# A change to a kernel

A Trainium2 kernel in raw Bass. Each change is traced through the code before it is run; then its result is given, and at the end why.

## The inputs

From the reference program:

~~~python
D_MODEL = 1024
BATCH = 1
SEQ = 512
DEPTH = 1
DEC_BATCH = 8
DEC_SEQ = 8
PAST_LEN = 4096
PAGE_SIZE = 128
HG_HEADS = 8
HG_DK = D_MODEL // HG_HEADS
HG_DV = HG_DK
HG_WIDTH = HG_HEADS * HG_DK
HG_CHUNK = 32
NSA_HEADS = 16
NSA_HD = D_MODEL // NSA_HEADS
NSA_KV_HEADS = 4
NSA_GROUP = NSA_HEADS // NSA_KV_HEADS
NSA_WIDTH = NSA_HEADS * NSA_HD
KV_WIDTH = NSA_KV_HEADS * NSA_HD
N_NSA_BRANCH = 3
CMP_BLOCK = 32
SEL_BLOCK = 64
SEL_TOPK = 8
WINDOW = 512
Q_BLOCK = 128
SEL_Q_BLOCK = 64
FORCE_BONUS = 1.0e4
ATT_SCALE = NSA_HD ** -0.5
N_BRANCH = 2
D_FF = 2816
CONV_W = 3
EPS = 1e-6
NEG = -1e30
IN_SPLITS = (HG_WIDTH,) * 4 + (NSA_WIDTH,) + (KV_WIDTH,) * 6 + (NSA_HEADS * N_NSA_BRANCH, N_BRANCH * D_MODEL)
IN_COLS = sum(IN_SPLITS)
IN_OFFSETS = [int(o) for o in np.cumsum(IN_SPLITS)[:-1]]
kernel_name = 'hybrid_hgrn2_nsa_convffn_step'
_drawn_inputs = setup_inputs
def setup_inputs(seed: int = 0) -> dict:
    key = jax.random.key(seed)
    ks = jax.random.split(key, 24)
    f32 = jnp.float32
    n_pages = PAST_LEN // PAGE_SIZE
    n_used = DEC_BATCH * n_pages
    n_pool = (5 * n_used + 3) // 4
    wb = min(WINDOW, PAST_LEN)
    nrm = lambda k, shape, s: jax.random.normal(k, shape, f32) * s
    page_table = jax.random.permutation(ks[0], n_pool)[:n_used].reshape(DEC_BATCH, n_pages).astype(jnp.int32)
    return {
        'x_prompt': nrm(ks[1], (BATCH, SEQ, D_MODEL), 1.0),
        'x_sample': nrm(ks[2], (DEC_BATCH, DEC_SEQ, D_MODEL), 1.0),
        'cache_cmp_kv': nrm(ks[3], (DEPTH, n_pool, PAGE_SIZE, 2, NSA_KV_HEADS, NSA_HD), 1.0),
        'cache_sel_kv': nrm(ks[4], (DEPTH, n_pool, PAGE_SIZE, 2, NSA_KV_HEADS, NSA_HD), 1.0),
        'page_table': page_table,
        'state_win_kv': nrm(ks[5], (DEPTH, DEC_BATCH, wb, 2, NSA_KV_HEADS, NSA_HD), 1.0),
        'state_hgrn': nrm(ks[6], (DEPTH, DEC_BATCH, HG_HEADS, HG_DK, HG_DV), 0.5),
        'state_conv': nrm(ks[7], (DEPTH, DEC_BATCH, CONV_W - 1, 2 * D_FF), 1.0),
        'w_in': nrm(ks[8], (DEPTH, D_MODEL, IN_COLS), D_MODEL ** -0.5),
        'hg_lb_logits': nrm(ks[9], (DEPTH + 1, HG_WIDTH), 0.1),
        'hg_norm_g': 1.0 + nrm(ks[10], (DEPTH, HG_DV), 0.05),
        'w_out': nrm(ks[11], (DEPTH, D_MODEL, D_MODEL), D_MODEL ** -0.5),
        'w_up': nrm(ks[12], (DEPTH, D_MODEL, 2 * D_FF), D_MODEL ** -0.5),
        'conv_w': nrm(ks[13], (DEPTH, CONV_W, 2 * D_FF), 0.5),
        'conv_b': nrm(ks[14], (DEPTH, 2 * D_FF), 0.01),
        'w_down': nrm(ks[15], (DEPTH, D_FF, D_MODEL), D_FF ** -0.5),
        'g_pre_mix': 1.0 + nrm(ks[16], (DEPTH, D_MODEL), 0.05),
        'g_post_mix': 1.0 + nrm(ks[17], (DEPTH, D_MODEL), 0.05),
        'g_pre_ffn': 1.0 + nrm(ks[18], (DEPTH, D_MODEL), 0.05),
        'g_post_ffn': 1.0 + nrm(ks[19], (DEPTH, D_MODEL), 0.05),
    }
def setup_inputs(seed=0):
    import zlib
    import numpy as np
    out = dict(_drawn_inputs(seed))
    spreads = {}
    factors = {'conv_b': 6.082}
    for name, (base, spread) in spreads.items():
        noise = np.random.default_rng([zlib.crc32(name.encode()), seed]).standard_normal(out[name].shape)
        drawn = base * np.exp(spread * noise) if base else spread * noise
        out[name] = __import__('jax').numpy.asarray(drawn.astype(out[name].dtype))
    for name, factor in factors.items():
        out[name] = (out[name] * factor).astype(out[name].dtype)
    return out
~~~

## The kernel

This version passes the check below. Parts that the changes do not touch are left out, as marked.

~~~python
import numpy as np
import concourse.bass as bass
from concourse import mybir
from contextlib import ExitStack
F32 = mybir.dt.float32
BF16 = mybir.dt.bfloat16
U32 = mybir.dt.uint32
I32 = mybir.dt.int32
ALU = mybir.AluOpType
ACT = mybir.ActivationFunctionType
AX = mybir.AxisListType
P = 128
D = 1024
T = 512
SB = 8
ST = 8
S = SB * ST
# ... lines 18 to 20 left out
PT = T // P
TT = PT + 1
# ... lines 23 to 27 left out
NH, G, R, HD = 16, 4, 4, 64
KV = G * HD
BR = 3
CB = 32
PB = T // CB
NPG = 32
SELB = 64
NSB = NPG * P // SELB
WIN = 512
# ... lines 37 to 41 left out
SCALE = HD ** -0.5
WB = 256
O_HQ, O_HF, O_HI, O_HG, O_NQ, O_KV = 0, D, 2 * D, 3 * D, 4 * D, 5 * D
O_NG = O_KV + 6 * KV
O_MG = O_NG + NH * BR
C_KS, C_VS, C_KW, C_VW = 2 * KV, 3 * KV, 4 * KV, 5 * KV
NSLOT = 4
U_KV = 4 * HH
U_KT = U_KV + 15
# ... lines 51 to 59 left out
B_WO = B_MG + 8
B_UP = B_WO + 4
B_DN = B_UP + NF
DN_T = [(0, 4), (4, 4), (8, 4), (12, 4), (16, 4), (20, 2)]
# ... lines 64 to 70 stand in the diff
def wait(eng, semaphore, value):
    if value > 0:
        eng.wait_ge(semaphore, value)
def build(nc, x_p, x_s, cache_c, cache_s, ptab, win_kv, st_hg, st_cv, w_in, lb_lg, hg_g, w_out, w_up,
# ... lines 75 to 77 left out
    with ctx:
        def sb(name, shape, dt=F32):
            return ctx.enter_context(nc.sbuf_tensor(name, shape, dt))
        def sem(name):
            return ctx.enter_context(nc.semaphore(name))
        ident = sb("ident", [P, P])
        identb = sb("identb", [P, P], BF16)
        ones = sb("ones", [P, P])
        zerob = sb("zerob", [P, P], BF16)
        penf = sb("penf", [P, P])
        penb = sb("penb", [P, P], BF16)
        hmask = sb("hmask", [P, P])
# ... lines 90 to 94 left out
        avm = sb("avm", [P, PT, R, CB])
# ... lines 96 to 119 left out
        gateq = sb("gateq", [P, SB, BR])
# ... lines 121 to 125 left out
        est = sb("est", [P, 2, 32])
# ... lines 127 to 130 left out
        def view(n, start=None):
            a = at[0] if start is None else start
            at[0] = a + n
            assert at[0] <= M, (at[0], M)
            return mem[:, a:a + n]
# ... lines 136 to 140 left out
        cmt = view(SB * 2 * KV).rearrange("p (b c) -> p b c", c=2 * KV)
        a_kvt = at[0]
        kvt = view(TT * 6 * KV).rearrange("p (i c) -> p i c", c=6 * KV)
        a_r = at[0]
        CROW = 4 * 2 * KV
# ... lines 146 to 149 left out
        qb, gb, eb, rb, fb, xb = [[view(N) for _ in range(2)] for _ in range(6)]
        vt = [view(TT * P).rearrange("p (i c) -> p i c", c=P) for _ in range(2)]
        vm = [view(CPT * P).rearrange("p (c v) -> p c v", v=P) for _ in range(PT)]
# ... lines 153 to 157 left out
        dec = [view(NCH + SB) for _ in range(2)]
        st = view((NCH + 1) * P).rearrange("p (c v) -> p c v", v=P)
        s0s = [view(SB * P).rearrange("p (b v) -> p b v", v=P) for _ in range(2)]
        s1s = view(SB * P).rearrange("p (b v) -> p b v", v=P)
        at[0] = a_h
        xt = [view(D) for _ in range(TT)]
        xn = [view(D) for _ in range(2)]
# ... lines 165 to 173 left out
        vcz = view(G * R * HD).rearrange("p (g r d) -> p g r d", g=G, r=R)
        a_d = at[0]
        nqT = view(KD * N).rearrange("p (k n) -> p k n", n=N)
        pr = [[view(T) for _ in range(2)] for _ in range(2)] + [[view(T), scanm[:, 0:T]]]
        pT = [[view(T).rearrange("p (j t) -> p j t", t=P) for _ in range(2)] for _ in range(2)]
        pcw = view(NH * PB).rearrange("p (h c) -> p h c", c=PB)
        pcm = view(NH * CB).rearrange("p (h c) -> p h c", c=CB)
        pcT = [view(T).rearrange("p (g t) -> p g t", t=P), avm.rearrange("p i r c -> p (i r c)").rearrange("p (g t) -> p g t", t=P)]
        at[0] = a_d
        SELW = NPG * P + S
        SCW = SELW + WIN + S
        sc = [view(SCW), None]
        nr = NSLOT * KD * WB // (PGC * KV)
        ering = [wring[:, s * PGC * KV:(s + 1) * PGC * KV].rearrange("p (g c) -> p g c", c=KV)
                 for s in [(B_MG % NSLOT * (nr // NSLOT) + i) % nr for i in range(nr)]]
        ering += [view(PGC * KV).rearrange("p (g c) -> p g c", c=KV) for _ in range(NKR + NVR - len(ering))]
        kTs = [[view(PGC * P) for _ in range(2)] for _ in range(2)]
        kTs.append([avm[:, :, :, :].rearrange("p i r c -> p (i r c)"), scanm[:, 0:PGC * P]])
        KB = (0, 1, 5)
        pTs = [view(PGC * P).rearrange("p (j q) -> p j q", q=P)]
        kring, vring = ering[0:NKR], ering[NKR:]
        sc[1] = view(SCW, a_kvt)
        osb = view(SB * HD).rearrange("p (b d) -> p b d", b=SB)
        kcs = view(2 * P).rearrange("p (g n) -> p g n", g=2)
# ... lines 198 to 204 stand in the diff
        a_x1 = a_kvt - SB * 2 * KV
        at[0] = a_x1
        x1 = view(TT * D).rearrange("p (i c) -> p i c", c=D)
        gqm, gqf = view(D), view(D)
        a_f = at[0]
        xr = [view(D) for _ in range(2)]
        hn = [view(D) for _ in range(2)]
        assert at[0] <= a_r
        at[0] = a_r + KD * N
        mgb = [view(N) for _ in range(2)]
        junk2 = view(D)
        wtail = view(D)
        mgb += [view(N) for _ in range(2)]
# ... lines 218 to 223 left out
        ext = [[view(EXT) for _ in range(2)] for _ in range(2)]
        CVW = EXT - 2
        cva = [[view(EXT) for _ in range(2)] for _ in range(2)]
        sge = [view(EXT) for _ in range(2)]
        cog = [view(2 * (2 + 2 * SB)) for _ in range(2)]
# ... lines 229 to 244 left out
        ps = ctx.enter_context(nc.psum_tensor("ps", [P, 8, 512], F32))
# ... lines 246 to 321 left out
        pg_g = [sem(f"pg_g{i}") for i in range(NKR)]
        pg_v = [sem(f"pg_v{i}") for i in range(NVR)]
        ek_ok = sem("ek_ok")
        ekT_ok = sem("ekT_ok")
# ... lines 326 to 334 stand in the diff
        eo_ok = sem("eo_ok")
        c1_ok = sem("c1_ok")
        c2_ok = sem("c2_ok")
        c3_ok = sem("c3_ok")
        c4_ok = sem("c4_ok")
        c5_ok = sem("c5_ok")
        c6_ok = sem("c6_ok")
        c7_ok = sem("c7_ok")
# ... lines 343 to 348 stand in the diff
        mge_ok = sem("mge_ok")
        mp = sem("mp")
        m0p = sem("m0p")
# ... lines 352 to 385 left out
        def wcols(b):
# ... lines 387 to 394 left out
            if b < B_NG:
                gp, rp = divmod(b - B_NQ, 2)
                o = O_NQ + 512 * gp + P * rp
                v4 = s.rearrange("p (k r e d) -> p k r e d", r=2, e=2, d=HD)
                return [(v4[:, :, r, e, :], w_in3[:, :, o + R * HD * e + r * HD:o + R * HD * e + (r + 1) * HD])
# ... lines 400 to 451 left out
        def n1_parts(v):
            return v[:, 0:NPR], v[:, NPR:NHF].rearrange("p (b t) -> p b t", t=ST)
        def hist(j, x):
# ... lines 455 to 461 stand in the diff
        NQ = NU // PT
        TLAG, VLAG = 2, 3
        NP = 5
        PIECES = [[(2 * 512 * k, 1024)] for k in range(4)] + [[(NPG * P, S), (SELW, WIN + S)]]
        def lands(ring, pages, window):
            n = []
            for kq in range(SB * (NPC + 1)):
                n.append((n[kq - ring] if kq >= ring else 0) + 16 * (pages if kq % (NPC + 1) < NPC else window))
            return n
        kland, gland = lands(NKR, PGC - len(K_POOL), 1), lands(NKR, len(K_POOL), 0)
        vland = lands(NVR, PGC, 1)
        def v_used(kq):
            bb, cc = divmod(kq - NVR, NPC + 1)
            return NC * bb + cc + 1
# ... lines 476 to 478 left out
        def _(sp):
# ... lines 480 to 488 left out
            for k, a in enumerate((g_pm, g_pf)):
# ... lines 490 to 504 left out
            for h in range(NH):
                sp.dma_start(gateq[h * ST:(h + 1) * ST, :, :],
                             gate_d.rearrange("(b t) c -> t b c", t=ST)[:, :, h * BR:(h + 1) * BR]).then_inc(gq_in, 16)
            def e_load(kq, what, pages):
                b, c = divmod(kq, NPC + 1)
                ring, sems = ((kring, pg_k), (vring, pg_v))[what]
                slot, signal = ring[kq % len(ring)], sems[kq % len(ring)]
                if c == NPC:
# ... lines 513 to 528 left out
            for s in range(NC * SB + LAG):
# ... lines 530 to 536 left out
                if 0 <= b < SB and c <= NPC:
                    kq = b * (NPC + 1) + c
                    if kq >= NVR:
                        sp.wait_ge(epv_ok, v_used(kq))
                    e_load(kq, 1, list(range(PGC)))
                for n in range(NKR // 2):
                    if s == NC * SB - 3 + 2 * n:
                        sp.wait_ge(ek_ok, 2 * (SB * (NPC + 1) - NKR + 2 * n + 2))
                        weights(B_MG + n)
            sp.wait_ge(epv_ok, NC * SB)
            weights(B_MG + NKR // 2)
            sp.wait_ge(eo_ok, SB)
# ... lines 549 to 571 left out
        def _(pool):
# ... lines 573 to 672 left out
            pool.wait_ge(es_ok, NC * SB)
            for q in range(KD - 1):
# ... lines 675 to 679 left out
                g.tensor_tensor(s1m[q % 2], a21, a22, ALU.add).then_inc(ms_ok, 1)
# ... lines 681 to 686 left out
            def sums_w(j):
# ... lines 688 to 692 left out
                g.tensor_tensor(s1w[j % 2], a21, a22, ALU.add).then_inc(sw_s, 1)
# ... lines 694 to 720 left out
        def _(act):
            a = nc.scalar
            n_a = [0]
            def link(ins):
                ins.then_inc(a_dn, 1)
                n_a[0] += 1
                act.wait_ge(a_dn, n_a[0])
# ... lines 728 to 758 left out
            def h_v(h):
# ... lines 760 to 763 left out
                a.activation(vt[h % 2][0:S, PT, :], ps[0:S, b0 + 1, 0:P], ACT.Copy).then_inc(vt_ok, 1)
# ... lines 765 to 770 left out
            def h_ktok(h):
# ... lines 772 to 774 left out
                a.activation(ktok_s[0:S, :], ps[0:S, 6, 0:P], ACT.Copy).then_inc(ktok_ok, 1)
# ... lines 776 to 824 left out
            for k, (op, os) in enumerate(((cmp_p, cmp_s), (sel_p, sel_s), (win_p, None))):
                c0 = 2 * KV * k
                act.dma_start(op[0, 0].rearrange("(i p) h g d -> p i (h g d)", p=P), kvt[:, 0:PT, c0:c0 + 2 * KV]).then_inc(kvo_out, 16)
                if os is not None:
                    act.dma_start(os[0].rearrange("b t h g d -> (b t) (h g d)"), kvt[0:S, PT, c0:c0 + 2 * KV]).then_inc(kvo_out, 16)
            for b in range(SB):
                act.dma_start(win_s[0, b, WIN - ST:WIN].rearrange("w h g d -> w (h g d)"),
                              kvt[b * ST:(b + 1) * ST, PT, C_KW:C_KW + 2 * KV]).then_inc(kvo_out, 16)
            act.wait_ge(ohg_ok, HH)
            act.wait_ge(hgo_out, 32 * HH)
            for u in range(U_KT, U_CM):
                br, gp = divmod(u - U_KT, 2)
                unit(u)
                a.activation(kT[:, br, gp, 0:T], ps[:, 2 * (u % 2), :], ACT.Copy)
                a.activation(kT[:, br, gp, T:N], ps[:, 2 * (u % 2) + 1, 0:S], ACT.Copy).then_inc(kT_ok, 1)
            for u in range(U_NQ, U_NG):
                unit(u)
                a.activation(halves(nqT[:, u - U_NQ, :]), pu(u), ACT.Copy, scale=SCALE).then_inc(nq_ok, 1)
# ... lines 843 to 849 left out
            def c_evac(i):
# ... lines 851 to 853 left out
                a.activation(pcT[i % 2], ps[:, 7, :].rearrange("p (g t) -> p g t", t=P), ACT.Copy).then_inc(cpT_ok, 1)
            c_exp(0)
            for n in range(NU + TLAG):
# ... lines 857 to 865 left out
                if m >= 0:
# ... lines 867 to 871 left out
                    a.activation(pT[m % 2][0][:, 0:i + 1, :], ps[:, 4, 0:(i + 1) * P].rearrange("p (j t) -> p j t", t=P),
                                 ACT.Copy).then_inc(pT_ok[0], 1)
                if n % NQ == NQ - 3 and n < NU - 3:
                    c_exp(n // NQ + 1)
            def e_c2(b):
                act.wait_ge(c1_ok, b + 1)
# ... lines 878 to 889 stand in the diff
                        act.wait_ge(enm_ok, b + 1)
                    for q, (o, n) in enumerate(PIECES[k]):
# ... lines 892 to 899 stand in the diff
            e_c2(0)
            e_c5(0)
            e_c7(0)
            for s in range(NC * SB + LAG):
                b, c = divmod(s, NC)
                if b < SB and c <= NPC:
                    kq = b * (NPC + 1) + c
                    if kq >= 3:
                        bb, cc = divmod(kq - 3, NPC + 1)
                        act.wait_ge(es_ok, NC * bb + cc + 1)
                    for gp in range(2):
                        act.wait_ge(ek_ok, 2 * kq + gp + 1)
                        a.activation(kTs[kq % 3][gp], ps[:, KB[(2 * kq + gp) % 3], :], ACT.Copy).then_inc(ekT_ok, 1)
                m = s - LAG
                if m >= 0:
                    bb, cc = divmod(m, NC)
                    act.wait_ge(et_ok, m + 1)
                    wait(act, epv_ok, m - 1)
                    src = ps[:, 4, :].rearrange("p (j q) -> p j q", q=P)
                    if cc < NC - 1:
                        ins = a.activation(pTs[m % 2], src, ACT.Copy)
                    else:
                        ins = a.activation(pTs[m % 2][0:S, 0:2, :], src[0:S, 0:2, :], ACT.Copy)
                    ins.then_inc(epT_ok, 1)
                for x in range(2):
                    if s == NC * SB + 6 + 2 * x:
                        act.wait_ge(m0p, x + 1)
                        a.activation(halves(mgb[x]), ps[:, 2 * x:2 * x + 2, 0:NHF], ACT.Sigmoid).then_inc(mge0_ok, 1)
                if b + 1 < SB:
                    if c == 1:
                        e_c2(b + 1)
                    if c == 4:
                        e_c5(b + 1)
                    if c == 7:
                        e_c7(b + 1)
                if 1 <= c < 5 and 0 < b <= SB:
                    e_exp(b - 1, [c - 1] if c < 4 else [3, 4])
            for q in range(KD - 1):
                m0, m1 = mgb[2 * ((q + 1) % 2):2 * ((q + 1) % 2) + 2]
                act.wait_ge(mp, 7 * q + 1)
                wait(act, mg_v, 5 * (q - 1) + 2)
                a.activation(p1b, ps[:, 0, 0:NHF], ACT.Copy).then_inc(mg_a, 1)
# ... lines 942 to 949 left out
            for i in range(TT):
# ... lines 951 to 956 left out
                else:
                    a.activation(wtail[0:S, 0:512], ps[0:S, 2 * w, :], ACT.Copy)
                    link(a.activation(wtail[0:S, 512:D], ps[64:64 + S, 2 * w, :], ACT.Copy))
# ... lines 960 to 965 left out
            for x in range(2):
                for y in range(2):
                    a.activation(ext[x][y][:, 0:2], ones[:, 0:2], ACT.Copy, scale=0.0)
            def f_out(j):
                act.wait_ge(cot_ok, j + 1)
                a.activation(cvo.rearrange("p (a c) -> p a c", a=2)[:, :, j * P:(j + 1) * P],
                             ps[0:NCO, 6 + j % 2, 0:2 * P].rearrange("p (a c) -> p a c", a=2), ACT.Copy).then_inc(cvo_ok, 1)
# ... lines 973 to 980 left out
            for j in range(NF):
# ... lines 982 to 984 left out
                for x in range(2):
                    es = ext[j % 2][x][:, EXS:EXT].rearrange("p (b t) -> p b t", t=ST + 2)
                    a.activation(es[:, :, 0:2], hist(j, x).rearrange("p (b w) -> p b w", w=2), ACT.Copy)
                act.wait_ge(pp, 7 * j + 1)
                a.activation(e0[:, 2:2 + NHF], ps[:, 0, 0:NHF], ACT.Copy).then_inc(up_a, 1)
# ... lines 990 to 993 left out
                a.activation(e0[:, 2:2 + NHF], ps[:, 0, 0:NHF], ACT.Copy).then_inc(up_a, 1)
# ... lines 995 to 1004 left out
            for h in range(2):
                for i in range(TT):
                    n = TR[i]
                    bank = (TT * h + i) % 8
# ... lines 1009 to 1016 left out
                    elif h == 0:
                        a.activation(junk3[0:n, 0:512], ps[0:n, bank, :], ACT.Square, accum_out=st_ss[0:n, 0, i:i + 1])
                        a.activation(fo[0:n, i, :], ps[0:n, bank, :], ACT.Copy).then_inc(fo_ok, 1)
                    else:
                        a.activation(junk3[0:n, 0:512], ps[0:n, bank, :], ACT.Square, accum_out=st_ss[0:n, 3, i:i + 1]).then_inc(fo_ok, 1)
# ... lines 1022 to 1025 left out
        def _(dve):
# ... lines 1027 to 1031 left out
            def link(ins):
                mark(ins)
                dve.wait_ge(v_dn, n_v[0])
# ... lines 1035 to 1096 left out
            def rowsum(n):
                for _ in range(n):
# ... lines 1099 to 1108 left out
                    else:
                        link(ins)
                        link(v.tensor_tensor(acc[:, 0:4 * KV], acc[:, 0:4 * KV], acc[:, 4 * KV:8 * KV], ALU.add))
                        v.tensor_tensor(cmt[:, b, :], acc[:, 0:2 * KV], acc[:, 2 * KV:4 * KV], ALU.add).then_inc(cg_used, 1)
# ... lines 1113 to 1228 left out
            def c_probs(i):
                dve.wait_ge(cex_ok, i + 1)
                link(v.tensor_tensor(pcw, pcw, cm01[:, i:i + 1, :].to_broadcast([P, NH, PB]), ALU.mult))
                link(v.tensor_reduce(cst1[:, 1, :], pcw, AX.X, ALU.add))
# ... lines 1233 to 1237 left out
            def heads_out(m):
                i, gp, r, _ = STEPS[m]
# ... lines 1240 to 1247 left out
            for n in range(NU + VLAG + 1):
# ... lines 1249 to 1257 left out
                if 0 <= m < NU:
                    i, gp, r, br = STEPS[m]
# ... lines 1260 to 1263 left out
                    v.tensor_scalar(w, w, ssm[:, m % 4, 0:1], gv[:, i, 8 * gp + r, 1 + br:2 + br], ALU.mult, ALU.mult).then_inc(pn_ok[0], 1)
# ... lines 1265 to 1274 left out
            def e_c4(b):
                dve.wait_ge(c3_ok, b + 1)
                v.tensor_reduce(cst2[:, 0:1], cbank[:, 256:384], AX.X, ALU.max, negate=True).then_inc(c4_ok, 1)
            def e_c6(b):
                dve.wait_ge(c5_ok, b + 1)
# ... lines 1280 to 1286 stand in the diff
                q = G * ST
                dve.wait_ge(c7_ok, b + 1)
                dve.wait_ge(c10_ok, b + 1)
                wait(dve, c9_ok, b)
                v.memset(imp[0:q, NSB:NSB + 1], BONUS)
                v.tensor_copy(imp[0:q, 1:NSB], cbank[0:q, 1:NSB])
                link(v.tensor_scalar(imp[0:q, 0:1], cbank[0:q, 0:1], BONUS, None, ALU.add))
                link(v.max(out=est[0:q, 0, 24:32], in_=imp[0:q, :]))
                link(v.match_replace(out=imr[0:q, :], in_to_replace=est[0:q, 0, 24:32], in_values=imp[0:q, :], imm_value=-1.0))
                link(v.tensor_tensor(pen32[0:q, :], imr[0:q, :], imp[0:q, :], ALU.is_equal))
                v.tensor_scalar(pen32[0:q, :], pen32[0:q, :], NEG, None, ALU.mult).then_inc(c8_ok, 1)
            def e_c10(b):
# ... lines 1299 to 1315 stand in the diff
            dve.wait_ge(kvo_out, 16 * (5 + SB))
            dve.wait_ge(gq_in, 16 * NH)
            e_c4(0)
            e_c6(0)
            e_c8(0)
            e_c10(0)
            for s in range(NC * SB + LAG + 1):
                b, c = divmod(s, NC)
                w = sc[b % 2]
                m = s - LAG - 1
                if m >= 0 and m % NC == NC - 1:
                    e_out(m // NC)
                if s == NC * SB + 8:
                    dve.wait_ge(et_ok, NC * (SB - 1))
                    link(v.tensor_tensor(mtw[0], b12, b11, ALU.subtract))
                if s == NC * SB + 9:
                    v.tensor_tensor(mtw[1], b22, mtw[0], ALU.subtract).then_inc(mt_ok, 1)
                if s == NC * SB + 10:
                    v.tensor_tensor(mtw[2], b22, b12, ALU.subtract)
                    dve.wait_ge(mt_ok, 1)
                if s == NC * SB + 11:
                    v.tensor_tensor(mtw[3], b21, mtw[1], ALU.subtract).then_inc(mt_ok, 1)
                if b < SB:
                    x = est[:, b % 2, :]
                    dve.wait_ge(es_ok, s + 1)
                    if b >= 2:
                        dve.wait_ge(et_ok, s - 2 * NC + 1)
                    dve.wait_ge(v_dn, n_v[0])
                    bank = ps[:, 2 + s % 2, :]
                    if c < NPC:
                        link(v.tensor_tensor(w[:, c * 512:(c + 1) * 512].rearrange("p (s k) -> p s k", k=SELB),
                                             bank.rearrange("p (s k) -> p s k", k=SELB),
                                             penq[b % 2][:, 8 * c:8 * c + 8].unsqueeze(2).to_broadcast([P, 8, SELB]), ALU.add))
                        v.tensor_reduce(x[:, c:c + 1], w[:, c * 512:(c + 1) * 512], AX.X, ALU.max).then_inc(esc_ok, 1)
                    elif c == NPC:
                        v.tensor_tensor(w[:, SELW:SELW + ST], bank[:, 0:ST], pen8[:, 1, :], ALU.add)
                        link(v.tensor_copy(w[:, SELW + ST:SELW + WIN], bank[:, ST:WIN]))
                        v.tensor_reduce(x[:, 10:11], w[:, SELW:SELW + WIN], AX.X, ALU.max).then_inc(esc_ok, 1)
                    else:
                        mark(v.tensor_tensor(w[:, NPG * P:SELW], bank[:, 0:S], pnew[:, b, :], ALU.add))
                        link(v.tensor_tensor(w[:, SELW + WIN:SCW], bank[:, S:2 * S], pnew[:, b, :], ALU.add))
                        mark(v.tensor_reduce(x[:, 8:9], w[:, NPG * P:SELW], AX.X, ALU.max))
                        v.tensor_reduce(x[:, 11:12], w[:, SELW + WIN:SCW], AX.X, ALU.max).then_inc(esc_ok, 1)
                        dve.wait_ge(esc_ok, s + 1)
                        v.tensor_reduce(x[:, 12:13], x[:, 0:9], AX.X, ALU.max, negate=True)
# ... lines 1361 to 1382 stand in the diff
                v.tensor_copy(onsa[:, :, T:N].rearrange("p k (b t) -> p b k t", t=ST),
                              cbank.rearrange("p (b k t) -> p b k t", k=KD, t=ST)).then_inc(ons_ok, 1)
            def merged(q, x):
# ... lines 1386 to 1395 left out
                else:
# ... lines 1397 to 1400 left out
                    v.tensor_tensor(ohg[:, j, :], ohg[:, j, :], m, ALU.add).then_inc(u_hT, 1)
            for q in range(KD - 1):
# ... lines 1403 to 1407 left out
                v.tensor_tensor(u2, p1b, p6, ALU.add).then_inc(mg_v, 1)
# ... lines 1409 to 1413 left out
                v.tensor_tensor(u3, p1b, p6, ALU.add).then_inc(mg_v, 1)
                dve.wait_ge(mg_v, 5 * q + 2)
                v.tensor_tensor(c22, u3, p5, ALU.add).then_inc(mg_v, 1)
                dve.wait_ge(mp, 7 * q + 6)
                v.tensor_tensor(u3, u3, p4, ALU.add).then_inc(mg_v, 1)
# ... lines 1419 to 1421 left out
                v.tensor_tensor(u2, u2, p5, ALU.add).then_inc(mg_v, 1)
            merged(KD - 1, 0)
            dve.wait_ge(par_in, 16 * 6)
            for i in range(TT + 1):
                if i < TT:
# ... lines 1427 to 1435 left out
                    v.tensor_tensor(x1[0:n, i, :], hv, xr[i % 2][0:n], ALU.add).then_inc(x1_ok, 1)
# ... lines 1437 to 1455 left out
            for j in range(NF):
# ... lines 1457 to 1469 left out
                v.tensor_tensor(u3, p1, p6, ALU.add).then_inc(up_v, 1)
# ... lines 1471 to 1476 left out
                v.tensor_tensor(u3, u3, p4, ALU.add).then_inc(up_v, 1)
# ... lines 1478 to 1493 left out
            def half_sums(i):
                n = TR[i]
                dve.wait_ge(fo_ok, TT + i + 1)
                v.tensor_tensor(st_ss[0:n, 3, i:i + 1], st_ss[0:n, 3, i:i + 1], st_ss[0:n, 0, i:i + 1], ALU.add).then_inc(ssum_ok, 1)
# ... lines 1498 to 1513 left out
        def _(pe):
# ... lines 1515 to 1577 left out
            t.transpose(ps[:, 4, 0:33], prow[:, :], ident[0:33, 0:33]).then_inc(econst, 1)
# ... lines 1579 to 1595 left out
            def h_keys(h):
# ... lines 1597 to 1601 left out
                t.transpose(ps[0:S, 6, 0:P], e[:, T:N], ident[:, :]).then_inc(ktr_ok, 1)
# ... lines 1603 to 1621 left out
            def h_out(h):
# ... lines 1623 to 1625 left out
                for i in range(PT):
                    pe.wait_ge(st_ok, 5 * h + i + 1)
                    t.matmul(ps[:, 7, i * P:(i + 1) * P], vv[:, i, :], att[:, i, :], start=True, stop=False,
                             skip_group_check=True)
# ... lines 1630 to 1683 left out
            for u in range(U_KT, U_CM):
                br, gp = divmod(u - U_KT, 2)
# ... lines 1686 to 1724 left out
            def c_transposes(i):
                pe.wait_ge(cpr_ok, i + 1)
                for g in range(G):
                    mm = t.transpose(ps[:, 7, g * P:(g + 1) * P], pcm[:, g * R:(g + 1) * R, :].rearrange("p r c -> p (r c)"), ident[:, :])
                mm.then_inc(cpt_ok, 1)
            def values(m):
                i, gp, r, br = STEPS[m]
                outs = [(e, 2 * gp + e, ps[64 * e:64 * e + 64, 6, 0:P]) for e in range(2)]
                if br == 0:
                    pe.wait_ge(cpT_ok, i + 1)
                    wait(pe, on_ok, m // 2)
                    for _, g, out in outs:
                        t.matmul(out, vcz[:, g, r, :], pcT[i % 2][:, g, :], start=True, stop=False, skip_group_check=True)
                pe.wait_ge(pT_ok[0], m + 1)
                pe.wait_ge(pT_ok[1], m + 1)
                for j in range(i + 1):
                    for e, g, out in outs:
                        c0 = (C_VS, C_VW)[br] + g * HD
                        mm = t.matmul(out, kvt[:, j, c0:c0 + HD], pT[m % 2][e][:, j, :], start=False,
                                      stop=(br == 1 and j == i), skip_group_check=True)
                mm.then_inc(pv_ok, 1)
            def masked_scores(n):
                i, gp, r, br = STEPS[n]
# ... lines 1748 to 1750 left out
                for e in range(2):
                    t.matmul(ps[:, b + e, i * P:w], identb[:, :], penb[:, :], start=True, stop=False, skip_group_check=True)
                for e in range(2):
                    mm = t.matmul(ps[:, b + e, 0:w], nqT[64 * e:64 * e + 64, 4 * gp + r, i * P:w], kT[64 * e:64 * e + 64, br, gp, 0:w],
                                  start=False, stop=True, skip_group_check=True)
# ... lines 1756 to 1761 left out
            for n in range(NU + VLAG):
# ... lines 1763 to 1765 left out
                if 0 <= m < NU:
# ... lines 1767 to 1769 left out
                    for e in range(2):
                        pe.wait_ge(pn_ok[e], m + 1)
                        wait(pe, pT_ok[e], m)
                        for j in range(i + 1):
                            mm = t.transpose(ps[:, 4 + e, j * P:(j + 1) * P], pr[m % 3][e][:, j * P:(j + 1) * P], ident[:, :])
                        mm.then_inc(t_ok, 1)
                if n >= VLAG:
                    values(n - VLAG)
                if n % NQ == NQ - 4 and n < NU - 4:
                    c_scores(n // NQ + 1)
            def e_c1(b):
                wait(pe, pq_ok, b)
                for gp in range(2):
                    mm = t.transpose(cbank[:, gp * P:(gp + 1) * P], cmt[:, b, gp * P:(gp + 1) * P], ident[:, :])
# ... lines 1784 to 1820 stand in the diff
                b, c = divmod(n, NC)
                kq = b * (NPC + 1) + c
                wait(pe, esc_ok, n - 1)
                for gp in range(2):
                    out = ps[64 * gp:64 * gp + 64, 2 + n % 2, :]
                    if c <= NPC:
                        pe.wait_ge(ekT_ok, 2 * kq + gp + 1)
                        mm = t.matmul(out, qbd[:, b, gp, :], kTs[kq % 3][gp], start=True, stop=True)
                    else:
                        for br in range(2):
                            mm = t.matmul(out[:, br * S:(br + 1) * S], qbd[:, b, gp, :], kT[:, br, gp, T:N], start=True, stop=True)
# ... lines 1832 to 1834 left out
            def gate0(x):
                w = wslot[B_MG % NSLOT].rearrange("p (k c) -> p k c", c=WB)
                if x == 0:
                    weights(B_MG)
                    pe.wait_ge(ekT_ok, 2 * SB * (NPC + 1))
                    pe.wait_ge(esc_ok, NC * SB)
# ... lines 1841 to 1850 left out
            for s in range(NC * SB + LAG):
                b, c = divmod(s, NC)
                m = s - LAG
                bb, cc = divmod(m, NC)
                keys = b < SB and c <= NPC
                kq = b * (NPC + 1) + c
                if keys:
                    pe.wait_ge(pg_k[kq % NKR], kland[kq])
                    pe.wait_ge(pg_g[kq % NKR], gland[kq])
                    for gp in range(2):
                        wait(pe, ekT_ok, 2 * kq + gp - 2)
                        bank = KB[(2 * kq + gp) % 3]
                        for j in range(PGC):
# ... lines 1864 to 1870 stand in the diff
                        for j in range(PGC):
                            mm = t.transpose(ps[:, 4, j * P:(j + 1) * P], sc[bb % 2][:, o + j * P:o + (j + 1) * P], ident[:, :])
                    else:
                        for j, o in enumerate((NPG * P, SELW + WIN)):
                            mm = t.transpose(ps[0:S, 4, j * P:(j + 1) * P], sc[bb % 2][:, o:o + S], ident[:, :])
                    mm.then_inc(et_ok, 1)
                if m >= 1:
                    e_values(m - 1)
                for x in range(2):
                    if s == NC * SB + 4 + 2 * x:
                        gate0(x)
                if 0 < s <= NC * SB:
                    scores(s - 1)
                if b + 1 < SB:
                    if c == 1:
# ... lines 1886 to 1894 stand in the diff
                pe.wait_ge(eo_ok, SB)
                heads = ident[:, :].rearrange("p (k e t) -> p k e t", e=2, t=ST)
                for b in range(SB):
                    for e in range(2):
                        mm = t.matmul(ps[64 * e:64 * e + 64, 7, b * S:(b + 1) * S], osb[:, b, :], heads[:, :, e, :], start=True, stop=True)
                mm.then_inc(sw_ok, 1)
            def product(bank, lhs, rhs, first, count):
                for k in range(KD // 2):
                    mm = t.matmul(ps[:, bank, 0:NHF], lhs[:, k, :], rhs[:, k, :], start=(first and k == 0),
                                  stop=(k == KD // 2 - 1), skip_group_check=True)
# ... lines 1905 to 1933 left out
            def cin():
                pe.wait_ge(cvi_in, 16)
                pe.wait_ge(hT_ok, TT + PT - 1)
                for j in range(NF):
                    for x in range(2):
                        mm = t.transpose(hist(j, x), cvi[:, x * FF + j * P:x * FF + (j + 1) * P], ident[0:2 * SB, 0:2 * SB])
                mm.then_inc(cin_ok, 1)
            for idx, (what, i) in enumerate(WSEQ):
# ... lines 1942 to 2002 left out
            for h in range(2):
                if h == 1:
                    pe.wait_ge(cvo_ok, NF)
                for q, (k0, nk) in enumerate(DN_T):
# ... lines 2007 to 2012 left out
                    for k, i in steps:
# ... lines 2014 to 2016 left out
                        bank = (TT * h + i) % 8
# ... lines 2018 to 2048 left out
~~~

## The check

Each version is built for the chip and then run in the instruction-level simulator with its race detector on. The run must end, and the outputs must be finite and agree with the reference within bounds. A version can fail by a data race, a semaphore race, a deadlock, NaN or inf, wrong values, a read of memory that it has not written, or a refusal by the build. The simulator fills memory that was never written with NaN and refuses most reads of bytes that still belong to an earlier tile. The race detector takes semaphore waits and drains, with what follows from them, as order. Queue order serves between TensorE's matmuls and transposes, except in the row-tile case below; on another engine it does not order a compute instruction's write after an earlier compute instruction's read, whatever the distance. It also counts as data races, when nothing orders them, two engines on one PSUM bank and 32-partition quadrant, reads included; two matmuls from different row tiles of one tiling mode into one bank and quadrant; and two Pool instructions in which different Q7 cores both read or both write the same 16 partitions, the cores being counted from each operand's start partition. A wait on an engine's compute instruction covers its earlier compute instructions. Most reads of SBUF or PSUM bytes last written under another tensor's name are refused, padding included.

## Change 1, to the kernel above

~~~diff
--- before.py
+++ after.py
@@ -64,7 +64,7 @@
 PGC = 4
 NPC = NPG // PGC
 NC = NPC + 2
-LAG = NC + 7
+LAG = NC + 4
 K_POOL = (0, 1, 2)
 KAHEAD, VAHEAD = 4, 4
 NKR, NVR = 6, 5
@@ -198,7 +198,8 @@
         pTs.append(view(PGC * P).rearrange("p (j q) -> p j q", q=P))
         assert at[0] <= a_kvt + PT * 6 * KV
         at[0] = a_vcz
-        psm, psg, pscT = view(P), view(P), [view(P) for _ in range(2)] + [hmask[:, :]]
+        psm, pscT = view(P), view(P)
+        ocmp = [view(P), view(P), hmask[:, :]]
         pair, imp, imr, pen32 = view(NSB), view(NSB + 1), view(NSB + 1), view(NSB + 1)
         penq = [view(NSB + 1) for _ in range(2)]
         assert at[0] <= a_d
@@ -326,9 +327,8 @@
         es_ok = sem("es_ok")
         esc_ok = sem("esc_ok")
         enm_ok = sem("enm_ok")
-        eex_ok = sem("eex_ok")
         ecf_ok = sem("ecf_ok")
-        epn_ok = sem("epn_ok")
+        eexp_ok = sem("eexp_ok")
         et_ok = sem("et_ok")
         epT_ok = sem("epT_ok")
         epv_ok = sem("epv_ok")
@@ -343,6 +343,8 @@
         c8_ok = sem("c8_ok")
         c9_ok = sem("c9_ok")
         c10_ok = sem("c10_ok")
+        cv_ok = sem("cv_ok")
+        ocmp_ok = sem("ocmp_ok")
         pq_ok = sem("pq_ok")
         sw_ok = sem("sw_ok")
         ons_ok = sem("ons_ok")
@@ -455,7 +457,7 @@
             c = (j % 16) * 4 * SB + x * 2 * SB
             return ps[:, 4 + j // 16, c:c + 2 * SB]
         cbank = ps[:, 7, :]
-        obank = ps[:, 6, :]
+        obank = [ps[:, 6, 2 * P * q:2 * P * (q + 1)] for q in range(2)]
         block = ctx.enter_context(nc.Block())
         STEPS = [(i, gp, r, br) for i in range(PT) for gp in range(2) for r in range(R) for br in range(2)]
         NU = len(STEPS)
@@ -878,12 +880,12 @@
                 a.activation(kcs, cbank[:, 0:2 * P].rearrange("p (g n) -> p g n", g=2), ACT.Copy, scale=1.0 / CB).then_inc(c2_ok, 1)
             def e_c5(b):
                 act.wait_ge(c4_ok, b + 1)
+                wait(act, c7_ok, b)
                 a.activation(psm, cbank[:, 256:384], ACT.Exp, bias=cst2[:, 0:1], accum_out=cst2[:, 1:2]).then_inc(c5_ok, 1)
             def e_c7(b):
                 act.wait_ge(c7_ok, b + 1)
-                if b >= 3:
-                    act.wait_ge(epv_ok, NC * (b - 3) + 1)
-                a.activation(pscT[b % 3], cbank[:, 384:512], ACT.Copy).then_inc(c10_ok, 1)
+                wait(act, cv_ok, b)
+                a.activation(pscT, cbank[:, 384:512], ACT.Copy).then_inc(c10_ok, 1)
             def e_exp(b, ks):
                 for k in ks:
                     if k == 0:
@@ -892,8 +894,7 @@
                         v = sc[b % 2][:, o:o + n]
                         ins = a.activation(v, v, ACT.Exp, bias=est[:, b % 2, 12 + (q > 0):13 + (q > 0)],
                                            accum_out=est[:, b % 2, 14 + k + (q > 0):15 + k + (q > 0)])
-                if 4 in ks:
-                    ins.then_inc(eex_ok, 1)
+                    ins.then_inc(eexp_ok, 1)
             act.wait_ge(pv_ok, NU)
             act.wait_ge(kvo_out, 16 * (5 + SB))
             act.wait_ge(qbd_ok, 1)
@@ -1280,7 +1281,6 @@
                 link(v.reciprocal(cst2[:, 2:3], cst2[:, 1:2]))
                 link(v.tensor_scalar(psm, psm, cst2[:, 2:3], None, ALU.mult))
                 wait(dve, c7_ok, b)
-                v.tensor_scalar(psg, psm, gateq[:, b, 0:1], 1.0 / CB, ALU.mult, ALU.mult)
                 pv2 = psm.rearrange("p (s c) -> p s c", c=2)
                 v.tensor_tensor(pair, pv2[:, :, 0], pv2[:, :, 1], ALU.add).then_inc(c6_ok, 1)
             def e_c8(b):
@@ -1299,17 +1299,20 @@
                 dve.wait_ge(c9_ok, b + 1)
                 v.tensor_copy(penq[b % 2], cbank[:, 64:64 + NSB + 1]).then_inc(pq_ok, 1)
                 dve.wait_ge(pq_ok, b + 1)
-            def e_scale(b, pieces):
-                for k in pieces:
-                    for q, (a, n) in enumerate(PIECES[k]):
-                        x = sc[b % 2][:, a:a + n]
-                        ins = v.tensor_scalar(x, x, est[:, b % 2, 20 + (q > 0):21 + (q > 0)], None, ALU.mult)
-                    ins.then_inc(epn_ok, 1)
+            def e_cmp(b):
+                dve.wait_ge(cv_ok, b + 1)
+                v.tensor_scalar(ocmp[b % 3], cbank[:, 256:384], gateq[:, b, 0:1], 1.0 / CB, ALU.mult, ALU.mult).then_inc(ocmp_ok, 1)
             def e_out(b):
                 dve.wait_ge(epv_ok, NC * (b + 1))
+                dve.wait_ge(ecf_ok, b + 1)
+                dve.wait_ge(ocmp_ok, b + 1)
+                o, w = ocmp[b % 3], obank[b % 2]
+                link(v.scalar_tensor_tensor(o, w[:, 0:P], est[:, b % 2, 20:21], o, ALU.mult, ALU.add))
                 for g in range(G):
-                    q = R * ST
-                    ins = v.tensor_copy(osb[q * g:q * g + q, b, :], obank[q * g:q * g + q, HD * (g % 2):HD * (g % 2) + HD])
+                    q = slice(R * ST * g, R * ST * (g + 1))
+                    d = HD * (g % 2)
+                    ins = v.scalar_tensor_tensor(osb[q, b, :], w[q, P + d:P + d + HD], est[q, b % 2, 21:22], o[q, d:d + HD],
+                                                 ALU.mult, ALU.add)
                 ins.then_inc(eo_ok, 1)
             b11, b12, b21, b22 = hquads()
             dve.wait_ge(pv_ok, NU)
@@ -1361,22 +1364,21 @@
                         v.tensor_reduce(x[:, 13:14], x[:, 10:12], AX.X, ALU.max, negate=True).then_inc(enm_ok, 1)
                 if c == 5 and 0 < b <= SB:
                     y = est[:, (b - 1) % 2, :]
-                    dve.wait_ge(eex_ok, b)
+                    dve.wait_ge(eexp_ok, NP * b)
                     link(v.tensor_reduce(y[:, 20:21], y[:, 14:19], AX.X, ALU.add))
                     link(v.reciprocal(y[:, 20:21], y[:, 20:21]))
                     link(v.reciprocal(y[:, 21:22], y[:, 19:20]))
                     v.tensor_tensor(y[:, 20:22], y[:, 20:22], gateq[:, b - 1, 1:3], ALU.mult).then_inc(ecf_ok, 1)
-                    dve.wait_ge(ecf_ok, b)
-                if 5 <= c < 8 and 0 < b <= SB:
-                    e_scale(b - 1, ([0, 1], [2, 3], [4])[c - 5])
+                if c == 0 and b < SB:
+                    e_cmp(b)
                 if b + 1 < SB:
                     if c == 2:
                         e_c4(b + 1)
                     if c == 4:
                         e_c6(b + 1)
-                    if c == 6:
+                    if c == 7:
                         e_c8(b + 1)
-                    if c == 8:
+                    if c == 9:
                         e_c10(b + 1)
             def swapped():
                 dve.wait_ge(sw_ok, 1)
@@ -1784,37 +1786,42 @@
                 mm.then_inc(c1_ok, 1)
             def e_c3(b):
                 pe.wait_ge(c2_ok, b + 1)
+                wait(pe, ocmp_ok, b)
                 for gp in range(2):
                     mm = t.matmul(cbank[64 * gp:64 * gp + 64, 256:384], qbd[:, b, gp, :], kcs[:, gp, :], start=True, stop=True)
                 mm.then_inc(c3_ok, 1)
             def e_c7(b):
                 pe.wait_ge(c6_ok, b + 1)
-                t.transpose(cbank[:, 384:512], psg, ident[:, :])
+                t.transpose(cbank[:, 384:512], psm, ident[:, :])
                 t.matmul(cbank[0:G * ST, 0:NSB], rmat[:, :], pair, start=True, stop=True).then_inc(c7_ok, 1)
             def e_c9(b):
                 pe.wait_ge(c8_ok, b + 1)
                 t.matmul(cbank[:, 64:64 + NSB + 1], rmatT[:, :], pen32[0:G * ST, :], start=True, stop=True).then_inc(c9_ok, 1)
+                pe.wait_ge(c10_ok, b + 1)
+                for gp in range(2):
+                    mm = t.matmul(cbank[gp * S:(gp + 1) * S, 256:384], pscT[:, gp * S:(gp + 1) * S],
+                                  cmt[:, b, KV + gp * P:KV + (gp + 1) * P], start=True, stop=True)
+                mm.then_inc(cv_ok, 1)
             def e_values(m):
                 bb, cc = divmod(m, NC)
+                out = obank[bb % 2]
                 if cc == 0:
-                    wait(pe, eo_ok, bb)
-                    pe.wait_ge(c10_ok, bb + 1)
-                    t.matmul(obank[:, 0:P], identb[:, :], zerob[:, :], start=True, stop=False, skip_group_check=True)
-                    for gp in range(2):
-                        t.matmul(obank[gp * S:(gp + 1) * S, 0:P], pscT[bb % 3][:, gp * S:(gp + 1) * S],
-                                 cmt[:, bb, KV + gp * P:KV + (gp + 1) * P], start=False, stop=False, skip_group_check=True)
+                    wait(pe, eo_ok, bb - 1)
+                    t.matmul(out[:, 0:P], identb[:, :], zerob[:, :], start=True, stop=False, skip_group_check=True)
+                    t.matmul(out[:, P:2 * P], identb[:, :], zerob[:, :], start=False, stop=False, skip_group_check=True)
                 pe.wait_ge(epT_ok, m + 1)
                 if cc <= NPC:
                     vq = bb * (NPC + 1) + cc
                     pe.wait_ge(pg_v[vq % NVR], vland[vq])
                 if cc <= NPC:
-                    parts = [(j, gp, vring[vq % NVR][:, j, gp * P:(gp + 1) * P]) for j in range(PGC) for gp in range(2)]
+                    parts = [(j, gp, int(cc == NPC), vring[vq % NVR][:, j, gp * P:(gp + 1) * P])
+                             for j in range(PGC) for gp in range(2)]
                 else:
-                    parts = [(br, gp, kvt[0:S, PT, (C_VS, C_VW)[br] + gp * P:(C_VS, C_VW)[br] + (gp + 1) * P])
+                    parts = [(br, gp, br, kvt[0:S, PT, (C_VS, C_VW)[br] + gp * P:(C_VS, C_VW)[br] + (gp + 1) * P])
                              for br in range(2) for gp in range(2)]
                 rows_in = P if cc <= NPC else S
-                for j, gp, values in parts:
-                    mm = t.matmul(obank[gp * S:(gp + 1) * S, 0:P], pTs[m % 2][0:rows_in, j, gp * S:(gp + 1) * S], values,
+                for j, gp, br, values in parts:
+                    mm = t.matmul(out[gp * S:(gp + 1) * S, br * P:(br + 1) * P], pTs[m % 2][0:rows_in, j, gp * S:(gp + 1) * S], values,
                                   start=False, stop=(cc == NC - 1 and j == 1), skip_group_check=True)
                 mm.then_inc(epv_ok, 1)
             def scores(n):
@@ -1864,7 +1871,7 @@
                             mm = t.transpose(ps[:, bank, j * P:(j + 1) * P], kring[kq % NKR][:, j, gp * P:(gp + 1) * P], ident[:, :])
                         mm.then_inc(ek_ok, 1)
                 if m >= 0:
-                    pe.wait_ge(epn_ok, NP * bb + min(cc // 2, NP - 1) + 1)
+                    pe.wait_ge(eexp_ok, NP * bb + min(cc // 2, NP - 1) + 1)
                     wait(pe, epT_ok, m)
                     if cc < NC - 1:
                         o = cc * 512 if cc < NPC else SELW
@@ -1886,9 +1893,9 @@
                         e_c1(b + 1)
                     if c == 2:
                         e_c3(b + 1)
-                    if c == 6:
+                    if c == 7:
                         e_c7(b + 1)
-                    if c == 8:
+                    if c == 9:
                         e_c9(b + 1)
             e_values(NC * SB - 1)
             def swap():
~~~

### Trace

1. Hunks in order.
- `LAG = NC + 4`: with NPC = 8 and NC = 10, LAG goes from 17 to 14.
- Buffers at a_vcz: psm, pscT and two ocmp views, with hmask as the third ocmp. psg and two pscT views go.
- Semaphores: eex_ok and epn_ok go; eexp_ok, cv_ok and ocmp_ok come.
- obank becomes two 256-column halves of bank 6.
- ACT: e_c5 and e_c7 get new waits; e_exp increments per piece.
- DVE: psg and e_scale go; e_cmp is added; e_out applies the coefficients; c8 and c10 move to c = 7 and 9.
- PE: e_c3 waits for ocmp_ok; e_c7 transposes psm; e_c9 gains two matmuls into bank 7; e_values uses two halves of bank 6 and a looser eo_ok wait.

2. Space and operands. Before: psm, psg and two pscT make 4·P. Now psm, pscT and two ocmp make 4·P, so there is no growth. `scalar_tensor_tensor(o, w[:, 0:P], est[...20:21], o, ...)` has one PSUM tensor, one SBUF tensor and an SBUF pointer scalar. The VectorE limit of one PSUM tensor input is kept. The per-group form uses partitions 32g to 32g+31 for every operand, so the starts agree. Legal.

3. Does the per-piece count fit? `ins.then_inc(eexp_ok, 1)` sits in the k loop, so each b gives 5. DVE waits `NP * b` at c = 5 for b−1, which is all five pieces. PE waits `NP * bb + min(cc // 2, NP - 1) + 1`. For m = 0 it needs 1, which ACT gives at s = 11, and PE is at s = 14. For cc = 8 it needs 5, given at s = 14 while PE is at s = 22. For bb = 7 the last pieces come at s = 84 (b = 8, c = 4), and cc = 8 is at s = 92. No block arises here.

4. Is sc reused too early with the smaller LAG? DVE at s = 20 waits `et_ok, s - 2*NC + 1` = 1, and at s = 29 it waits 10. Those transposes run at PE steps 14 and 23, and each followed its eexp_ok wait. The overwrite is ordered.

5. Do the values survive deferred normalisation? est column 20 sums columns 14:19 (selected pages plus new tokens), and column 21 uses 19 (window). Parts go to br 0 for cc < 8, br 1 for cc = 8, and both at cc = 9. The halves match the coefficients that e_out applies. The compressed part is multiplied by gate 0 and 1/CB in e_cmp, as psg once was. The arithmetic agrees.

6. Are the written-bits right? At cc = 0 the first zero matmul has start=True and clears the bits of all bank 6, the other half's included. The data of that half stays, and its accumulation has ended because e_values goes in m order. The second zero matmul with start=False finds clear bits in P:2P and overwrites with zeros. Sums are sound, though both halves are one physical bank, which step 8 takes up.

7. Bank 7: the new matmuls in e_c9. PE does `t.matmul(cbank[:, 64:64 + NSB + 1], ...).then_inc(c9_ok, 1)`, then `pe.wait_ge(c10_ok, b + 1)`, then two matmuls into `cbank[gp * S:(gp + 1) * S, 256:384]`, the last incrementing cv_ok. DVE's e_c10(b) is `dve.wait_ge(c9_ok, b + 1)` and `v.tensor_copy(penq[b % 2], cbank[:, 64:64 + NSB + 1]).then_inc(pq_ok, 1)`.
Does anything put the two matmuls after this copy or before it? After c9_ok reaches b+1, PE waits only for c10_ok. That comes from ACT's e_c7 copy into pscT, and DVE's e_c8 has already waited for it (`dve.wait_ge(c10_ok, b + 1)`) before it produced c8_ok. PE had to wait for c8_ok to run the c9 matmul, so the c10_ok wait is already satisfied and holds nothing.
PE's pq_ok wait is in e_c1(b+1), later. DVE waits for cv_ok only in e_cmp, after e_c10 in its queue.
So for b = 0 the DVE read of bank 7, all 128 partitions, and the PE writes of bank 7, partitions 0–127, are unordered. The columns differ (64:129 against 256:384), but the Trainium skill's PSUM page says that a different address in the same bank and quadrant still collides. The functions are printed in full here. The same pair recurs for every b at c = 9.

8. Bank 6: `wait(pe, eo_ok, bb - 1)`. For bb = 1 the value is 0 and `wait` emits nothing. e_values(10) runs at PE step s = 25. DVE's e_out(0) runs at its step 24 (m = 9), after `epv_ok` reaches 10, and reads `obank[0]`, bank 6 columns 0:256, on all quadrants. PE's zero matmul for bb = 1 writes bank 6 columns 256:512.
Is there another order? PE at s = 25 has done scores(23), whose esc_ok wait is 22, that is DVE step 21. It then waits for epT_ok 11, from ACT at s = 24, which waits for et_ok and epv_ok 9. The e_exp(1) pieces wait for enm_ok 2, from DVE step 19. None reaches DVE's e_out(0) at step 24.
For bb = 4 the wait asks eo_ok ≥ 3, e_out(2), while e_out(3) is unordered with the writes. For bb = 7 it is the same with e_out(6). A second bank conflict, on the same grounds.

9. Remaining places. psm is rewritten by e_c5(b) after `wait(act, c7_ok, b)`, so the transpose and its reads come first. pscT is rewritten after `wait(act, cv_ok, b)`. cbank 256:384 is rewritten by e_c3(b+1) after ocmp_ok, so e_cmp has read it. ocmp[b % 3]: e_cmp(3) at s = 30 follows e_out(0) at s = 24 on DVE, with linked waits between, so the order holds.

10. Could it hang? e_c3(b+1) at PE step 10b+2 waits for ocmp_ok b+1, from e_cmp(b) at DVE step 10b. That needs es_ok 10b+1, which scores(10b) gives at PE step 10b+1, before. cv_ok b+1 comes from e_c9(b) one block earlier. e_c9 needs c8_ok from DVE step c = 7, whose scores come at PE step 8, before PE step 9. No cycle appears in the printed lines.

11. Weighing. Two PSUM bank conflicts stand. The earliest met is bank 7, the cv matmuls of e_c9(0) against DVE's e_c10(0) copy, where no wait orders either way. The bank 6 overlap of e_out(bb−1) with e_values of bb is next. Both hold whatever the timing for a detector that goes by ordering. Values and semaphore counts otherwise agree. The forecast is a data race on a PSUM bank.

Verdict before the run: it fails with a data race (chance of passing: 4 in 100).

### Result

The version failed with a data race.

~~~text
PsumBankConflict: PSUM bank conflict (core 0): DVE READ(ps) and the earlier PE WRITE(ps) both use PSUM bank 7, partitions 0-31, and nothing orders them: the earlier instruction is PE instruction #2574 and engine DVE is only synchronized with PE instructions through #2573.
Prior Instruction I-13998 :  PE Matmult wait:S[c10_ok]>=1 out=[dt.float32@ps_set+3840:[[4096, 64], [1, 128]]] in=[dt.float32@mem_set+17664:[[48892, 128], [1, 128]], dt.float32@mem_set+37312:[[48892, 128], [1, 64]]] start_tensor_calc=True stop_tensor_calc=True tile_size=(128, 64) tile_position=(0, 0) 
Current Instruction I-8880 : DVE TensorCopy wait:S[c9_ok]>=1 out=[dt.float32@mem_set+37955:[[48892, 128], [1, 65]]] in=[dt.float32@ps_set+3648:[[4096, 128], [1, 65]]]  update:S[pq_ok]++1
~~~

## Trying a fix

Step 7 found it: PE #2574 is e_c9(0)'s first 256:384 matmul, I-8880 e_c10's copy; bank 7. The matmuls need pq_ok, one step later because DVE's step needs PE's next scores. Same slip: e_c1 against e_cmp, and step 8's bank 6; waits cure both.

~~~diff
--- before.py
+++ after.py
@@ -1781,5 +1781,5 @@
                     c_scores(n // NQ + 1)
             def e_c1(b):
-                wait(pe, pq_ok, b)
+                wait(pe, ocmp_ok, b)
                 for gp in range(2):
                     mm = t.transpose(cbank[:, gp * P:(gp + 1) * P], cmt[:, b, gp * P:(gp + 1) * P], ident[:, :])
@@ -1798,4 +1798,6 @@
                 pe.wait_ge(c8_ok, b + 1)
                 t.matmul(cbank[:, 64:64 + NSB + 1], rmatT[:, :], pen32[0:G * ST, :], start=True, stop=True).then_inc(c9_ok, 1)
+            def e_cv(b):
+                pe.wait_ge(pq_ok, b + 1)
                 pe.wait_ge(c10_ok, b + 1)
                 for gp in range(2):
@@ -1807,5 +1809,5 @@
                 out = obank[bb % 2]
                 if cc == 0:
-                    wait(pe, eo_ok, bb - 1)
+                    wait(pe, eo_ok, bb)
                     t.matmul(out[:, 0:P], identb[:, :], zerob[:, :], start=True, stop=False, skip_group_check=True)
                     t.matmul(out[:, P:2 * P], identb[:, :], zerob[:, :], start=False, stop=False, skip_group_check=True)
@@ -1889,4 +1891,6 @@
                 if 0 < s <= NC * SB:
                     scores(s - 1)
+                if b < SB and c == 0:
+                    e_cv(b)
                 if b + 1 < SB:
                     if c == 1:
~~~

Bank 7 becomes one chain: copy, pq_ok, e_cv, cv_ok, e_cmp, ocmp_ok, e_c1. No cycle appears: at PE step 10b, scores(10b-1) already feeds e_c10(b); at 10b+1, scores(10b) feeds e_cmp(b). PE's eo_ok wait at 10bb+15 needs DVE step 10bb+14, whose predecessor needs only scores already issued. No space changes. The remaining risk is a buffer reuse in left-out lines under the shorter LAG. Chance of passing: 80 in 100.

The patched version passed the check.

The pass bears out the three added orders together; none was tested alone, nor was the patched version run on a chip. It cures the fault. `wait(pe, eo_ok, bb)` gives up the overlap of one block's values with the previous block's `e_out`; the halves of bank 6 now buy none. The wait in `e_c3` is redundant. "needs only scores already issued" is false: for bb from 1 to 6 that step also waits for `et_ok`.

## Why change 1 failed

The PSUM page of the Trainium skill gives the rule: two engines on one bank and quadrant collide whatever the columns. In the kernel before the change the compressed-value matmuls went to `obank`, and PE's next write to bank 7 was `e_c1`, behind `wait(pe, pq_ok, b)`. That page reports an error status and wrong read data for such an overlap, so a chip run with overlap would be harmed (not run).

The trace in hindsight. The forecast was right, and step 7 decided it with the exact pair in the message.

One count is false. Step 11, "Two PSUM bank conflicts stand": the printed lines show at least three. `e_cmp(0)` reads bank 7 at DVE step 0, while `e_c1(1)` writes it at PE step 1 behind only `pq_ok` 1, which DVE gave earlier. Step 9 tested `e_c3` alone. So "is next", said of bank 6 in step 11, is false too: this pair meets at PE step 1, and bank 6 at PE step 25. In the patched version `e_c1` waits for `ocmp_ok`.

Step 8's bank 6 conflict recounts correctly: PE step 25 against DVE step 24. The run of the failing version stopped before it, so no run shows it. The patched version restores the wait for `bb`.

No deciding step rested on left-out lines. The failing run left the hang and value checks unsettled; the patched version passed both, with its added waits.

To carry over. When an access to PSUM is added or moved, list every other engine's access to the same bank in the same 32-partition quadrants, reads included, and require for each pair a wait that puts one after the other; disjoint columns give no order, and a wait already met through another engine adds none.
